# A change to a kernel

A Trainium2 kernel in raw Bass. Each change is traced through the code before it is run; then its result is given, and at the end why.

## The inputs

From the reference program:

~~~python
D_MODEL = 1024
BATCH = 1
SEQ = 1024
DEPTH = 2
N_MIXERS = 3
EPS = 1e-6
D_FF = 4 * D_MODEL
MLSTM_HEADS = 4
MLSTM_DV = D_MODEL // MLSTM_HEADS
MLSTM_DQK = MLSTM_DV // 2
MLSTM_CHUNK = 128
GATE_SOFTCAP = 15.0
MLSTM_QK = MLSTM_HEADS * MLSTM_DQK
MLSTM_IN = 2 * MLSTM_QK + 2 * D_MODEL + 2 * MLSTM_HEADS
DIFF_HEADS = 8
DIFF_DH = D_MODEL // (2 * DIFF_HEADS)
DIFF_DV = 2 * DIFF_DH
Q_BLOCK = 128
ROPE_THETA = 10000.0
SSD_INNER = 2 * D_MODEL
SSD_HEADDIM = 64
SSD_HEADS = SSD_INNER // SSD_HEADDIM
SSD_GROUPS = 8
SSD_STATE = 128
SSD_CONV = 4
SSD_CHUNK = 128
SSD_BC = SSD_GROUPS * SSD_STATE
SSD_CONV_DIM = SSD_INNER + 2 * SSD_BC
SSD_IN = SSD_INNER + SSD_CONV_DIM + SSD_HEADS
kernel_name = 'hybrid_mlstm_diffattn_ssd_trunk'
~~~

The reference program's inputs, by name, type and shape:

~~~text
x: float32 [1, 1024, 1024]
ln_mix: float32 [2, 1024]
ln_mlp: float32 [2, 1024]
w_up: float32 [2, 1024, 4096]
w_down: float32 [2, 4096, 1024]
ln_f: float32 [1024]
mlstm_w_in: float32 [1, 1024, 3080]
mlstm_b_gate: float32 [1, 8]
mlstm_norm: float32 [1, 1024]
mlstm_w_out: float32 [1, 1024, 1024]
diff_w_in: float32 [1, 1024, 3072]
diff_lam: float32 [1, 4, 64]
diff_norm: float32 [1, 128]
diff_w_out: float32 [1, 1024, 1024]
ssd_w_in: float32 [0, 1024, 6176]
ssd_conv_w: float32 [0, 4, 4096]
ssd_conv_b: float32 [0, 4096]
ssd_dt_bias: float32 [0, 32]
ssd_A_log: float32 [0, 32]
ssd_D: float32 [0, 32]
ssd_norm: float32 [0, 2048]
ssd_w_out: float32 [0, 2048, 1024]
~~~

## The kernel

This version passes the check below. Parts that the changes do not touch are left out, as marked.

~~~python
import math
import concourse.bass as bass
from concourse import mybir
from contextlib import ExitStack
import numpy as np
D = 1024
S = 1024
P = 128
NT = D // P
HALF = S // 2
NB = S // P
DFF = 4 * D
MH = 4
# ... lines 14 to 19 left out
PIECE = 2
# ... lines 21 to 43 left out
        self.engine, self.sem, self.base, self.n = engine, sem, 0, 0
    def link(self, ins):
        ins.then_inc(self.sem, 1)
        self.n += 1
        self.engine.wait_ge(self.sem, self.base + self.n)
# ... lines 49 to 59 left out
def trunk(nc, x, ln_mix, ln_mlp, w_up, w_down, ln_f, m_w_in, m_b, m_norm, m_w_out,
# ... lines 61 to 65 left out
    G_MIX = [1, 1 + 6 + 8]
    G_OUT = [G_MIX[0] + 6, G_MIX[1] + 24]
    MIX_UNITS = MH - 1
    PRODUCTS = 21
# ... lines 70 to 81 left out
    SECOND = [[2, 3], [0, 2]]
    LENT = [4, 5]
    IN_RING = [2, 2]
    BY_ACT = 1
# ... lines 86 to 129 left out
    def norm_at(e, half=1):
        return e + 1 + sum(e > by_halves or (e == by_halves and half == 1) for by_halves in (2, 4))
    B_LOADS = {}
    for slot in range(3):
# ... lines 134 to 137 left out
    for slot in range(3):
# ... lines 139 to 143 left out
    with ExitStack() as ctx:
        def sem(name):
            return ctx.enter_context(nc.semaphore(name))
        def sb(name, shape, dt=f32, stack=ctx):
            return stack.enter_context(nc.sbuf_tensor(name, shape, dt))
# ... lines 149 to 173 left out
        w_raw = sb("w_raw", [P, 2, NT, P])
        w_hi = sb("w_hi", [P, 2, NT, P], f32r)
        w_lo = sb("w_lo", [P, 2, NT, P], f32r)
# ... lines 177 to 187 left out
        one = ((hi_low, hi_high), (lo_low, lo_high))
        def piece(t, d, half):
# ... lines 190 to 192 left out
        with ExitStack() as s:
# ... lines 194 to 200 left out
            rows_hl = sb("rows_hl", [P, S], f32r, stack=s)
# ... lines 202 to 245 left out
        sc, gate_in, rows = sq, relu, flat(acc[:, :, :])
# ... lines 247 to 284 left out
        g_m = mo[0:MH, 1, 0]
# ... lines 286 to 293 left out
        aps = ctx.enter_context(nc.psum_tensor("aps", [P, 4, HALF], f32))
# ... lines 295 to 308 left out
        w_ld = [sem("w_ld0"), sem("w_ld1")]
        w_split = sem("w_split")
# ... lines 311 to 338 left out
        dve_chain, act_chain, pool_chain = sem("dve_chain"), sem("act_chain"), sem("pool_chain")
        lam_sums, lam_exp = sem("lam_sums"), sem("lam_exp")
        gate_act, gate_dve = sem("gate_act"), sem("gate_dve")
        gt_done, gates_ready = sem("gt_done"), sem("gates_ready")
        sel_ready, rb_done, nm_ready = sem("sel_ready"), sem("rb_done"), sem("nm_ready")
# ... lines 344 to 351 left out
        mx_done, mx_evac, mx_mid = sem("mx_done"), sem("mx_evac"), sem("mx_mid")
# ... lines 353 to 366 left out
        on_ready, y_act_hi = sem("on_ready"), sem("y_act_hi")
# ... lines 368 to 374 left out
        def _(sp):
            def load_panel(g, slot, src):
                if g is not None:
                    sp.wait_ge(w_split, g - 2)
                sp.dma_start(w_raw[:, slot], src).then_inc(w_ld[slot], 16)
# ... lines 380 to 393 left out
            def swap_halves(hd, j):
                sp.wait_ge(evac, 2 * (G_MIX[1] + 3 * hd + j + 1))
                for q, r in enumerate([32, 0, 96, 64]):
                    sp.dma_start(swap[32 * q:32 * q + 32, j], a_next[r:r + 32, j]).then_inc(swapped[j], 16)
            def swap_first(j, half):
                cut = slice(half * HALF, (half + 1) * HALF)
                sp.wait_ge(evac, 2 * (G_MIX[1] + j) + half + 1)
# ... lines 401 to 440 left out
            def save_x(t, i, role):
                for part in range(2):
                    sp.dma_start(xm[t][:, part], one[part][i - 1][:, tokens(role)].bitcast(f32)).then_inc(x21_saved if t == X21 else x1122_saved, 16)
# ... lines 444 to 456 left out
            def first_inputs():
                def panel(p):
                    base, step = MIX_COLS[p]
                    g = G_MIX[0] + p
# ... lines 461 to 491 left out
            def mix_loads(unit):
                first = PRODUCTS * unit
                for s in range(STAGES):
# ... lines 495 to 505 left out
                    if j < STAGES * MIX_UNITS:
                        sp.wait_ge(mx_done, first + 3 * s + 3)
                        load_operand(j)
                    if unit + 1 < MIX_UNITS and 2 <= s <= 5:
                        name, used = [("a12", 9), ("a11", 15), ("a21", 18), ("a22", 21)][s - 2]
                        sp.wait_ge(mx_lo, first + used)
                        load_raw(name, unit + 1)
            def mixer_loads(layer):
                def six(i, first=False):
                    g = G_MIX[layer] + 6 * i
                    for p in range(6):
                        col = (p % 3) * D + (2 * i + p // 3) * P
                        if not first:
# ... lines 519 to 528 left out
                        load_panel(g + p, (G_MIX[layer] + p) % 2, tiles(a_w, col))
                        if first and p == 5:
                            sp.wait_ge(act_ready, 32 * layer + 16)
                            sp.dma_start(hspill, h[:, :, :]).then_inc(spilled, 16)
                if layer == 0:
                    first_inputs()
                    for unit in range(MIX_UNITS):
# ... lines 536 to 541 left out
                if layer == 0:
                    sp.wait_ge(mx_lo, PRODUCTS * (MIX_UNITS - 1) + 15)
                for p in range(2):
                    g = G_OUT[layer] + p
# ... lines 546 to 551 left out
                def out_weights(p):
                    load_panel(G_OUT[layer] + p, (G_OUT[layer] + p) % 2, tiles(w, p * P))
                for t in range(NT):
                    if t == IN_RING[layer]:
# ... lines 556 to 564 left out
                    done = first_reloaded if t < IN_RING[layer] else reloaded[t >= EARLY[layer]]
# ... lines 566 to 568 left out
                sp.wait_ge(half_done, 2 * (G_OUT[layer] + 3))
# ... lines 570 to 593 left out
            def mlp_loads(layer):
# ... lines 595 to 600 left out
                sp.wait_ge(w_split, G_OUT[layer] + 7)
                load_a("a12u", up_block(layer, 0, 1, 2))
                sp.wait_ge(half_done, 2 * (G_OUT[layer] + 8))
# ... lines 604 to 659 left out
        def _(pool):
            nc.gpsimd.memset(w_raw[:, 0], 0.0).then_inc(const_ok, 1)
# ... lines 662 to 673 left out
                                    fill=NEG, base=0, pattern=[[-1, P]],
                                    channel_multiplier=1).then_inc(const_ok, 1)
            elsewhere = [0]
            def low_part(g, slot, high, value):
                pool.wait_ge(high, value)
                for t in range(0, NT, PIECE):
                    last = nc.gpsimd.tensor_tensor(w_lo[:, slot, t:t + PIECE], w_raw[:, slot, t:t + PIECE],
# ... lines 681 to 692 stand in the diff
                    last = nc.gpsimd.tensor_tensor(hi[:, cut], w_raw[:, slot, cut],
                                                   ones[:, :].unsqueeze(1).broadcast_to([P, piece, P]), ALU.mult)
                last.then_inc(pool_chain, 1)
                pool.wait_ge(pool_chain, 4 + g - elsewhere[0])
                for cut in cuts:
                    last = nc.gpsimd.tensor_tensor(lo[:, cut], w_raw[:, slot, cut],
                                                   hi[:, cut].bitcast(f32), ALU.subtract)
                last.then_inc(w_split, 1)
            split(1, 1, 1, first=True, piece=PIECE)
            split(2, 0, 1)
            def pairs(start, end):
# ... lines 704 to 709 stand in the diff
                    if layer == 1:
                        pool.wait_ge(half_done, 2 * G_OUT[layer])
                        pool.wait_ge(on_ready, AH - 1)
                    else:
                        pool.wait_ge(mx_done, PRODUCTS * MIX_UNITS)
                elif layer == 1:
                    pool.wait_ge(rot_ready, 2 * AH)
                for t in range(start, end):
                    if layer == 0:
                        pool.wait_ge(y_out, 4 * (t * P // MV + 1))
                    else:
                        pool.wait_ge(oy_out, 2 * (t + 1))
                    for half in range(2):
                        cuts = [slice(c, c + PIECE * P) for c in range(0, HALF, PIECE * P)]
# ... lines 724 to 730 stand in the diff
                                last = nc.gpsimd.tensor_tensor(
                                    piece(hi, t, half)[:, cut].rearrange("p (b c) -> p b c", c=P),
                                    y.rearrange("p (b c) -> p b c", c=P),
                                    ones[:, :].unsqueeze(1).broadcast_to([P, PIECE, P]), ALU.mult)
                            last.then_inc(y_early_hi, 1)
                            pool.wait_ge(y_early_hi, early_at(layer, t, half) - 2 * IN_RING[0])
                        for cut in cuts:
                            y = h[:, t, half * HALF + cut.start:half * HALF + cut.stop]
                            last = nc.gpsimd.tensor_tensor(piece(lo, t, half)[:, cut], y,
                                                           piece(hi, t, half)[:, cut].bitcast(f32), ALU.subtract)
                        last.then_inc(y_early, 1)
            def rotate(hd, j):
                x, partner = a_next[:, j], swap[:, j]
                pool.wait_ge(swapped[j], 64 * hd + 64)
                cuts = [slice(c, c + PIECE * P) for c in range(0, S, PIECE * P)]
# ... lines 746 to 753 left out
            def rotate_first(j):
                x, partner = a_next[:, j], swap[:, j]
                for half in range(2):
                    pool.wait_ge([first_swapped, swapped][half][j], 64)
                    done = first_rot if half == 0 else pool_rot
                    cuts = [slice(c, c + PIECE * P) for c in range(half * HALF, (half + 1) * HALF, PIECE * P)]
# ... lines 760 to 767 left out
            def attention_head(i, a, more=True, first=False):
                g = 3 * (a + 1) + G_MIX[1]
                for p in range(3):
                    if first and p < 2:
# ... lines 772 to 774 left out
                    if first and p == 1:
                        pool.wait_ge(w_split, G_MIX[1] + 3)
                    if more and not (first and p == 0):
                        split(g + p + 6 * i, (g + p) % 2, (g + p + 1) // 2 + 3 * i, piece=PIECE)
# ... lines 779 to 809 left out
            def combine_x(t, q):
# ... lines 811 to 824 left out
                for n in range(2):
                    for c in range(0, HALF, PIECE * P):
                        cut = slice(c, c + PIECE * P)
                        last = nc.gpsimd.tensor_tensor(dst[:, n, cut], a[:, n, cut], b[:, n, cut], ALU.subtract)
                last.then_inc(t_raw, 1)
            def weight_sums(unit):
                before = PRODUCTS * (unit - 1)
# ... lines 832 to 849 left out
            def first_sum(unit, n):
                pool.wait_ge(mx_lo, PRODUCTS * unit + n + 1)
                pool.wait_ge(mx_sum, sum_at(unit, "s2", n))
                by_cuts(mraw["a11"][:, n], s2_raw[:, n], mraw["a11"][:, n], ALU.add).then_inc(mx_sum, 1)
            def scaled(unit, i, role, n, ready, value):
                pool.wait_ge(ready, value)
                dst, half = mix_block(unit, i, role, n), tokens(role)
                for c in range(0, HALF, PIECE * P):
                    cut = slice(c, c + PIECE * P)
                    last = nc.gpsimd.tensor_tensor(dst[:, cut], dst[:, cut], rstd_bc[:, half, cut], ALU.mult)
                last.then_inc(mx_fin, 1)
            def mix_unit(unit):
                for n in range(3):
                    first_sum(unit, n)
                for n in range(3):
                    scaled(unit, 1, 1, n, mx_evac, PRODUCTS * unit + 3 + n + 1)
                if unit == MIX_UNITS - 1:
                    split_early(0, 0, IN_RING[0])
                for n in range(3):
                    scaled(unit, 1, 2, n, mx_mid, 3 * unit + n + 1)
                for n in range(3):
                    scaled(unit, 2, 2, n, mx_evac, PRODUCTS * unit + 15 + n + 1)
                if unit + 1 < MIX_UNITS:
# ... lines 873 to 875 left out
            split(3, 1, 2, piece=PIECE)
            combine_x(T2, 0)
            split(4, 0, 2, piece=PIECE)
            combine_x(T2, 1)
            split(5, 1, 3, piece=PIECE)
            combine_x(T3, 0)
            split(6, 0, 3, piece=PIECE)
# ... lines 883 to 885 left out
            weight_sums(0)
            for unit in range(MIX_UNITS):
                mix_unit(unit)
            for layer in range(2):
                g = G_OUT[layer]
                if layer == 1:
                    split(g, 1, (g + 1) // 2, piece=PIECE)
# ... lines 893 to 899 stand in the diff
                pool.wait_ge(y_early, early_at(layer, EARLY[layer] - 1, 1))
                split(g + 2, 1, (g + 3) // 2, free=2 * g, piece=PIECE, to=third)
                split(g + 3, 0, (g + 3) // 2, piece=PIECE)
                split(g + 4, 1, (g + 5) // 2, free=2 * (g + 1) + 1, piece=PIECE)
                split(g + 5, 0, (g + 5) // 2, piece=PIECE)
                pairs(g + 6, g + 8)
                mlp(layer)
                if layer == 0:
                    elsewhere[0] += 4
                    pool.wait_ge(cs_ld, 32)
                    attention_head(0, 0, first=True)
# ... lines 911 to 917 left out
        def _(pe):
            def half_panel(g, slot, half, hi, lo, ready=None, base=0, hooks={}, order=range(NT), taken=None, weights=None):
                wh, wl = (w_hi[:, slot], w_lo[:, slot]) if weights is None else weights
                if half == 0:
                    pe.wait_ge(w_split, g)
                pe.wait_ge(evac, 2 * g + half - 1 if taken is None else taken)
                for n, k in enumerate(order):
                    if ready is not None:
                        pe.wait_ge(ready, base + emitted(k, half) + 1)
                    rh, rl = piece(hi, k, half), piece(lo, k, half)
                    nc.tensor.matmul(dps[:, half], wh[:, k], rh, start=(n == 0), stop=False)
                    nc.tensor.matmul(dps[:, half], wl[:, k], rh, start=False, stop=False)
                    last = nc.tensor.matmul(dps[:, half], wh[:, k], rl, start=False,
                                            stop=(n == NT - 1))
                    if n in hooks:
                        hooks[n]()
                last.then_inc(half_done, 1)
            def dense(x_in, g0, slot0, start, end):
                for u in range(start, end):
                    p, half, k = u // 16, (u // 8) % 2, u % 8
                    g, slot = g0 + p, (slot0 + p) % 2
                    if k == 0:
                        if half == 0:
                            pe.wait_ge(w_split, g)
                        pe.wait_ge(evac, 2 * g + half - 1)
                    rh, rl = (piece(t, k, half) for t in x_in)
                    nc.tensor.matmul(dps[:, half], w_hi[:, slot, k], rh, start=(k == 0), stop=False)
                    nc.tensor.matmul(dps[:, half], w_lo[:, slot, k], rh, start=False, stop=False)
                    last = nc.tensor.matmul(dps[:, half], w_hi[:, slot, k], rl, start=False, stop=(k == NT - 1))
# ... lines 947 to 978 left out
            def first_panels(g, e):
                half_panel(g, g % 2, 0, *one, act_ready, 16 * e, order=HIGH_FIRST)
                half_panel(g, g % 2, 1, *one, act_ready, 16 * e, order=HIGH_FIRST,
                           hooks={1: lambda: broadcast_half(e, 0), 5: lambda: second_half_sums(e)})
                half_panel(g + 1, (g + 1) % 2, 0, *one, hooks={2: lambda: broadcast_half(e, 1)})
                half_panel(g + 1, (g + 1) % 2, 1, *one)
            def panels(g, slot0, n, hi, lo, ready=None, base=0, skip=0):
                for p in range(skip, n):
                    for half in range(2):
                        half_panel(g + p, (slot0 + p) % 2, half, hi, lo,
                                   ready if p == 0 else None, base)
# ... lines 990 to 1027 left out
            def half_product(layer, unit, s, q, hook=None, first=None):
                up = unit % 2 == 0
                g = stage_of(unit, s)
                slot, ring = (2 * g + q) % 3, b_ring[g % 3]
# ... lines 1032 to 1035 left out
                for n in range(2):
                    for k in range(4):
# ... lines 1038 to 1043 left out
                        wh, wl = A_HI[slot][:, 2 * k + n], A_LO[slot][:, 2 * k + n]
# ... lines 1045 to 1050 left out
                    if first is not None and n == 0:
                        last.then_inc(first, 1)
# ... lines 1053 to 1090 left out
            def out_tile(layer, half, k):
                g, slot, (hi, lo) = G_OUT[layer], G_OUT[layer] % 2, y_parts(layer)
                rh, rl = piece(hi, k, half), piece(lo, k, half)
                nc.tensor.matmul(dps[:, half], w_hi[:, slot, k], rh, start=(k == 0), stop=False)
                nc.tensor.matmul(dps[:, half], w_lo[:, slot, k], rh, start=False, stop=False)
                return nc.tensor.matmul(dps[:, half], w_hi[:, slot, k], rl, start=False, stop=(k == NT - 1))
            def first_tile(layer, half, k):
                if k == half == 0:
                    pe.wait_ge(w_split, G_OUT[layer])
                    if layer == 0:
                        pe.wait_ge(mx_evac, PRODUCTS * MIX_UNITS)
                    else:
                        pe.wait_ge(evac, 2 * G_OUT[layer])
# ... lines 1104 to 1109 left out
            def second_tiles(layer, half, start, end):
                g, (hi, lo) = G_OUT[layer] + 1, y_parts(layer)
                slot, to = g % 2, aps[:, SECOND[layer][half]]
                if half == start == 0:
                    pe.wait_ge(w_split, g)
                for k in range(start, end):
                    rh, rl = piece(hi, k, half), piece(lo, k, half)
                    nc.tensor.matmul(to, w_hi[:, slot, k], rh, start=(k == 0), stop=False)
                    nc.tensor.matmul(to, w_lo[:, slot, k], rh, start=False, stop=False)
                    last = nc.tensor.matmul(to, w_hi[:, slot, k], rl, start=False, stop=(k == NT - 1))
# ... lines 1120 to 1126 left out
            def other_panels(layer):
                g, y = G_OUT[layer], y_parts(layer)
                half_panel(g + 2, g % 2, 0, *y, taken=2 * g + 1, weights=third)
                half_panel(g + 2, g % 2, 1, *y, taken=2 * g + 3, weights=third)
                half_panel(g + 3, (g + 1) % 2, 0, *y)
                half_panel(g + 3, (g + 1) % 2, 1, *y)
                with pe.Fori(2, 4) as i:
                    panels(g + 2 * i, g % 2, 2, *y)
            def sum_pair(p):
                pe.wait_ge(sq_added, p + 1)
                for j in range(NB):
                    first = p == 0 and j == 0
                    last = nc.tensor.matmul(mps[:, 0, j:j + 1], squares_of(2 * p)[:, j // 4, (j % 4) * P:(j % 4 + 1) * P],
                                            ones[:, 0:1], start=first, stop=True, skip_group_check=not first)
                last.then_inc(ss_done if p == NT // 2 - 1 else sq_summed, 1)
            pe.wait_ge(const_ok, 4)
            for s in range(NT + 2):
# ... lines 1144 to 1158 left out
                if s >= 2:
# ... lines 1160 to 1162 left out
                    for half in range(2):
                        pe.wait_ge(act_ready, 2 * d + half + 1)
                        rh, rl = (piece(v, d, half) for v in one)
                        if d > 0:
                            nc.tensor.matmul(dps[to, half], w_hi[:, 0, d, to], rl, start=False, stop=False)
                        last = nc.tensor.matmul(dps[both, half], w_hi[:, 0, d, both], rh, start=(d == 0),
                                                stop=(d == NT - 1))
                        if d == 0:
                            nc.tensor.matmul(dps[to, half], w_hi[:, 0, d, to], rl, start=False, stop=False)
# ... lines 1172 to 1175 left out
            half_panel(G_MIX[0], G_MIX[0] % 2, 0, *one, hooks={3: lambda: broadcast_rstd(0)})
            half_panel(G_MIX[0], G_MIX[0] % 2, 1, *one)
            def gate_transposes():
                pe.wait_ge(gate_act, 2)
# ... lines 1180 to 1183 left out
            def broadcast_rows(hd):
                pe.wait_ge(sel_ready, hd + 1)
                for j in range(2):
                    for half in range(2):
                        last = nc.tensor.matmul(aps[:, 2 * j + half], sel[:, j], rows_hl[:, half * HALF:(half + 1) * HALF],
                                                start=True, stop=True)
                last.then_inc(rb_done, 1)
            def mix_steps(unit, start, end):
                for step in range(start, end):
                    n, k = PRODUCTS * unit + step // 4, step % 4
                    j = n // 3
                    to, hi, lo = mix_bank(n), mix_slot(w_hi, n), mix_slot(w_lo, n)
# ... lines 1196 to 1207 left out
                    if k == 3:
                        last.then_inc(mx_done, 1)
            def mlstm_chunks(hd, feed, early=lambda s, half: None):
                keys, vals, queries = mixed(hd)
                pe.wait_ge(nm_ready, hd + 1)
                for s in range(NB + 1):
                    if s < NB:
                        c, n, b = s, 8 * hd + s, s % 2
                        tok = slice(c * P, (c + 1) * P)
                        if c == 0:
                            if hd == 0:
                                pe.wait_ge(evac, 2 * (G_MIX[0] + 4))
# ... lines 1220 to 1249 left out
            def mlstm_core(hd, feed):
                feed(12)
                mlstm_chunks(hd, feed)
                for j in range(2):
                    pe.wait_ge(hy_ready, 2 * hd + j + 1)
                    for c in range(NB):
                        last = nc.tensor.transpose(aps[:, 2 * j + c // 4, (c % 4) * P:(c % 4 + 1) * P],
# ... lines 1257 to 1264 stand in the diff
                feed = Feed(lambda u, v: mix_steps(hd, u, v), 4 * PRODUCTS)
                mlstm_core(hd, feed)
                feed(10)
                broadcast_rows(hd + 1)
                feed(4 * PRODUCTS)
            def last_y(half, j, to):
                n = 2 * half + j + 1
# ... lines 1272 to 1296 left out
            def scores(hd, m, first=False):
                n = 8 * hd + m
                w = max(P * (m + 1), 2 * P)
                if m == 4 and not first:
                    pe.wait_ge(oy_out, 2 * hd)
                for c in range(2):
                    if m > 0 or not first:
# ... lines 1304 to 1312 left out
            def attention_start(hd, feed=lambda n: None, first=False):
                pe.wait_ge(q_repeated, 64 * hd + 64)
                pe.wait_ge(qk_ready, hd + 1)
                scores(hd, 0, first)
                feed(FEED)
                pe.wait_ge(evac, 2 * (G_MIX[1] + 3 * hd + 3))
                if not first:
# ... lines 1320 to 1352 left out
            def attention_first(hd, feed, first=False, early=lambda j: None):
                feed(FEED_AT[0][0])
                early(0)
                scores(hd, 1, first)
                feed(FEED_AT[1][0])
                early(1)
                if not first:
# ... lines 1360 to 1362 left out
            def attention_rest(hd, feed, early, plan=FEED_AT, first=False):
                for s in range(2, NB + 1):
                    if s < NB:
                        scores(hd, s, first)
# ... lines 1367 to 1371 left out
            first_panels(G_MIX[1], 2)
            panels(G_MIX[1], G_MIX[1] % 2, 4, *one, skip=2)
            def head_feed(i, a, total=FEED):
                g = G_MIX[1] + 3 * (a + 1) + 1
                return Feed(lambda u, v: dense(one, g + 6 * i, g % 2, u, v), total)
# ... lines 1377 to 1390 left out
            attention_start(0, first=True)
            attention_first(0, head_feed(0, 0), first=True)
# ... lines 1393 to 1425 left out
            def last_sums(squares, first=False):
                for j in range(4):
                    last = nc.tensor.matmul(aps[:, 1, 4 + j:5 + j], squares[:, j * P:(j + 1) * P], ones[:, 0:1],
                                            start=(first and j == 0), stop=True,
                                            skip_group_check=not (first and j == 0))
# ... lines 1431 to 1433 left out
            last_sums(acc[:, 1], first=True)
# ... lines 1435 to 1442 left out
        def _(act):
# ... lines 1444 to 1449 left out
            for j in range(2):
                act.dma_start(w_raw[:, 0, :, 32 * j:32 * j + MH],
# ... lines 1452 to 1456 left out
            def emit(e, d, half, n, ready, value):
# ... lines 1458 to 1462 left out
                if half == tokens(1):
                    last = nc.scalar.activation(b_ring[d // 4][:, 0, d % 4], src, ACT.Copy,
# ... lines 1465 to 1467 left out
            def second_high_part(layer):
                g = G_OUT[layer] + 1
                act.wait_ge(w_ld[0], 16 * (g // 2))
                if layer == 0:
                    act.wait_ge(mx_done, PRODUCTS * MIX_UNITS)
                else:
                    act.wait_ge(half_done, 2 * (g - 1))
                nc.scalar.activation(w_hi[:, 0], w_raw[:, 0], ACT.Copy).then_inc(second_hi, 1)
            def split_y(layer):
                for half in range(2):
# ... lines 1478 to 1481 left out
                    for t in range(EARLY[layer], NT):
                        cut = slice(half * HALF, (half + 1) * HALF)
                        nc.scalar.activation(piece(one[0], t, half), h[:, t, cut], ACT.Copy).then_inc(ysplit, 1)
# ... lines 1485 to 1493 left out
            def a_split(layer, unit, j):
# ... lines 1495 to 1512 left out
                elif a >= 1:
                    act.wait_ge(half_done, 2 * (G_OUT[layer] + 6 + a))
                nc.scalar.activation(kt_view(A_HI[a % 3]), half_of(RAW[name], q), ACT.Copy).then_inc(a_hi, 1)
            def b_split(layer, unit, s, q):
# ... lines 1517 to 1522 left out
                if unit == 0:
                    if s == 2 and IN_RING[layer]:
                        act.wait_ge(half_done, 2 * (G_OUT[layer] + NT))
# ... lines 1526 to 1528 left out
                    if s == 5:
                        for n in range(2):
                            d = 4 + 2 * q + n
                            last = nc.scalar.activation(to[:, n], h_block(2, 2, q)[:, n], ACT.Copy,
# ... lines 1533 to 1537 left out
                else:
# ... lines 1539 to 1548 left out
                    last = nc.scalar.activation(to, tiles_of(src, q), ACT.Copy)
                last.then_inc(b_hi, 1)
            def minuend(layer, q):
                for n in range(2):
                    d = 2 * q + n
                    last = nc.scalar.activation(a22d[:, d], h_block(1, 2, q)[:, n], ACT.Copy,
                                                scale=gain[:, ROW[2 * layer + 1], d:d + 1])
                last.then_inc(x12_ready, 1)
            def copy_out(layer, unit, s, q):
                act.wait_ge(hs_done, half_stage(layer, unit, s, q))
                if s == 0:
                    nc.scalar.activation(tiles_of(h11, q), x_bank(q), ACT.Copy).then_inc(p1_read, 1)
                elif s == 2:
                    nc.scalar.activation(tiles_of(h22, q), z_bank(q), ACT.Copy).then_inc(p5_read, 1)
                elif s == 3:
                    nc.scalar.activation(tiles_of(h12, q), x_bank(q), ACT.Copy).then_inc(u2_read, 1)
# ... lines 1565 to 1571 left out
            def last_emit(layer, n):
# ... lines 1573 to 1585 left out
                else:
                    to = piece(one[0], d, half)
# ... lines 1588 to 1595 left out
                nc.scalar.activation(to, h[:, d, cut], ACT.Copy,
# ... lines 1597 to 1662 left out
            def first_high_part(n):
                g = G_MIX[1] + n
                act.wait_ge(w_ld[g % 2], 16 * ((g + 1) // 2))
# ... lines 1666 to 1669 left out
                nc.scalar.activation(w_hi[:, g % 2], w_raw[:, g % 2], ACT.Copy).then_inc(first_hi, 1)
# ... lines 1671 to 1680 left out
            def out_half(n, j):
# ... lines 1682 to 1685 left out
                nc.scalar.activation(fout[:, n, j * HALF:(j + 1) * HALF], out_bank(n, j), ACT.Copy,
# ... lines 1687 to 1691 left out
            def last_scale_of(n):
                nc.scalar.activation(h[:, 2 + n, HALF:S], h[:, 2 + n, HALF:S], ACT.Copy,
# ... lines 1694 to 1698 left out
            for d in range(NT):
                cuts = [slice(0, HALF), slice(HALF, S)]
                act.wait_ge(xt_done, d + 1)
                nc.scalar.activation(h[:, d, cuts[1]], aps[:, 2 * (d % 2) + 1], ACT.Copy).then_inc(x_copied, 1)
                for half in range(2):
                    act.wait_ge([xt_copied, x_copied][half], d + 1)
                    nc.scalar.activation(piece(one[0], d, half), h[:, d, cuts[half]], ACT.Copy,
# ... lines 1706 to 1713 left out
            def scale_x(d):
                act.wait_ge(low_spilled if d < 4 else spilled, 16)
                act.wait_ge(act_ready, 16)
                nc.scalar.activation(h[:, d], h[:, d], ACT.Copy, scale=gain[:, ROW[0], d:d + 1]).then_inc(t_scaled, 1)
            def high_of_t(t, q):
# ... lines 1719 to 1724 left out
                nc.scalar.activation(t_hi_at(t, q), t_raw_at(t, q), ACT.Copy).then_inc(t_hi, 1)
            def mix_high(n):
                unit, s, i = n // PRODUCTS, n % PRODUCTS // 3, n % 3
                if n < 4:
                    act.wait_ge(half_done, 12 if n < 2 else 14)
                else:
                    act.wait_ge(mx_done, n - 3)
# ... lines 1732 to 1737 left out
                nc.scalar.activation(mix_slot(w_hi, n), mix_weight(n), ACT.Copy).then_inc(mx_hi, 1)
            def mix_highs(unit, start, end):
                for step in range(start, end):
                    n = PRODUCTS * unit + step // 4
                    if step % 4 == 3 and n + 4 < PRODUCTS * MIX_UNITS:
# ... lines 1743 to 1751 left out
            nc.scalar.activation(g_li, g_ti, ACT.Copy, scale=CAP).then_inc(gate_act, 1)
# ... lines 1753 to 1761 left out
            nc.scalar.activation(g_out[64:64 + MH], g_akey, ACT.Exp).then_inc(gate_act, 1)
            ch.link(nc.scalar.activation(rows[32:32 + MH], g_astate, ACT.Exp, scale=-1.0))
            nc.scalar.activation(rows_hl[32:32 + MH], rows[32:32 + MH], ACT.Copy)
            nc.scalar.activation(rows_hl[0:MH], g_m, ACT.Copy, scale=-1.0).then_inc(gate_act, 1)
            act.wait_ge(gates_ready, 1)
            def ring_highs():
                act.wait_ge(p_ready, 8 * (MH - 1))
                for t in range(IN_RING[0]):
                    act.wait_ge(y_out, 4 * (t * P // MV + 1))
                    for half in range(2):
                        nc.scalar.activation(y_parts(0)[0](t, half), h[:, t, half * HALF:(half + 1) * HALF],
                                             ACT.Copy).then_inc(y_act_hi, 1)
            def gate_out(hd):
                if hd == 0:
                    act.wait_ge(evac, 2 * (G_MIX[0] + 6))
# ... lines 1777 to 1779 left out
            def mlstm_core(hd, feed):
# ... lines 1781 to 1786 left out
                for s in range(NB + 1):
                    if s < NB:
# ... lines 1789 to 1792 left out
                        if c < NB - 1:
                            nc.scalar.activation(kw[:, b], aps[:, b, 0:P], ACT.Copy, scale=cols[:, 2, c, ds(hd, 1)])
                        nc.scalar.activation(vt[:, b, 0:MV], aps[:, b, P:3 * P], ACT.Copy).then_inc(v_ready, 1)
# ... lines 1796 to 1798 left out
                                             bias=cols[:, 0, c, ds(hd, 1)]).then_inc(e_ready, 1)
                        feed(3)
                        if hd == 0 and s in (2, 3):
                            for q in range(2):
                                high_of_t(T3 if s == 2 else T4, q)
                    if s >= 1:
                        c, n, b = s - 1, 8 * hd + s - 1, (s - 1) % 2
                        act.wait_ge(n_done, n + 1)
# ... lines 1807 to 1818 stand in the diff
                                         bias=cols[:, 0, c, hd:hd + 1]).then_inc(e_ready, 1)
                decay(0)
                for s in range(NB + 1):
                    if s < NB:
                        c, n, b = s, 8 * hd + s, s % 2
                        act.wait_ge(a_done, n + 1)
                        if c >= 2:
                            act.wait_ge(n_done, n - 1)
                        if c < NB - 1:
                            nc.scalar.activation(kw[:, b], aps[:, b, 0:P], ACT.Copy, scale=cols[:, 2, c, hd:hd + 1])
                        nc.scalar.activation(vt[:, b, 0:MV], aps[:, b, P:3 * P], ACT.Copy).then_inc(v_ready, 1)
# ... lines 1830 to 1833 left out
                    if s >= 1:
                        c, n, b = s - 1, 8 * hd + s - 1, (s - 1) % 2
                        act.wait_ge(n_done, n + 1)
                        nc.scalar.activation(hn[:, c], aps[:, 2 + b, 0:MV + 1], ACT.Copy)
# ... lines 1838 to 1843 left out
            for hd in range(MH - 1):
                mlstm_core(hd, Feed(lambda u, v: mix_highs(hd, u, v), 4 * PRODUCTS))
            mlstm_last()
            split_y(0)
            emissions(1, G_OUT[0])
# ... lines 1849 to 1853 left out
            def split_q(hd, c):
                if c == 0:
                    act.wait_ge(rot_ready, 2 * hd + 1)
                nc.scalar.activation(q_hi[MAP[c], c], a_next[MAP[c], 0], ACT.Copy).then_inc(qk_hi, 1)
            def split_k(hd):
                act.wait_ge(rot_ready, 2 * hd + 2)
                for c in range(2):
                    nc.scalar.activation(k_st[MAP[c], c], a_next[MAP[c], 1], ACT.Copy).then_inc(qk_hi, 1)
# ... lines 1862 to 1870 left out
            def attention_start(hd):
                exponentials(hd, 0)
                act.wait_ge(vt_done, hd + 1)
                for j in range(2):
                    last = nc.scalar.activation(vtok[:, 4 * j:4 * j + 4],
                                                mps[:, j].rearrange("p (n d) -> p n d", d=P), ACT.Copy)
                last.then_inc(vt_ready, 1)
            def step(hd, s, more=False, follows=True):
                m, n = s - 1, 8 * hd + s - 1
                for t in range(BATCHES[m]):
# ... lines 1881 to 1885 left out
                    nc.scalar.activation(at[:, 3 * t:3 * t + k],
                                         mps[:, u % 2, 0:k * P].rearrange("p (n d) -> p n d", d=P),
                                         ACT.Copy).then_inc(t_out, 1)
# ... lines 1889 to 1897 left out
                nc.scalar.activation(o8[:, m], mps[:, 0, 3 * P:4 * P], ACT.Copy,
# ... lines 1899 to 1904 left out
            def early_highs(t):
                act.wait_ge(oy_out, 2 * (t + 1))
                if t < IN_RING[1]:
                    act.wait_ge(rot_ready, 2 * AH)
                else:
                    act.wait_ge(half_done, 2 * G_OUT[1])
                hi, _ = y_parts(1)
                for half in range(2):
                    nc.scalar.activation(piece(hi, t, half), h[:, t, half * HALF:(half + 1) * HALF],
                                         ACT.Copy).then_inc(y_act_hi, 1)
# ... lines 1915 to 1933 left out
            emissions(3, G_OUT[1])
# ... lines 1935 to 1946 left out
        def _(dve):
            ch = Chain(dve, dve_chain)
            def emit(e, d, half, n):
                cut = slice(half * HALF, (half + 1) * HALF)
                dve.wait_ge(emit_hi, n + 1)
                if e == 0:
                    nc.vector.scalar_tensor_tensor(piece(one[1], d, half), h[:, d, cut], gain[:, ROW[e], d:d + 1],
                                                   piece(one[0], d, half).bitcast(f32), ALU.mult,
# ... lines 1955 to 2003 left out
            def split_y(layer, halves=(0, 1)):
                hi, lo = one
                for half in halves:
                    for t in range(EARLY[layer], NT):
# ... lines 2008 to 2010 left out
                        nc.vector.tensor_tensor(piece(lo, t, half), h[:, t, cut],
                                                piece(hi, t, half).bitcast(f32),
                                                ALU.subtract).then_inc(hid_ready, 1)
            def out_product(layer):
                g, e = G_OUT[layer], 2 * layer + 1
# ... lines 2016 to 2022 left out
                for d in range(2, NT):
                    late = d >= EARLY[layer]
                    done = sum(LATE[:layer + 1]) if late else sum(EARLY[:layer + 1]) - sum(IN_RING[:layer + 1])
# ... lines 2026 to 2031 left out
                    for half in range(2):
                        add_h(G_OUT[layer] + d, d, half)
# ... lines 2034 to 2274 left out
            def first_low_part(n):
                slot = (G_MIX[1] + n) % 2
                dve.wait_ge(first_hi, n + 1)
                nc.vector.tensor_tensor(w_lo[:, slot], w_raw[:, slot], w_hi[:, slot].bitcast(f32),
                                        ALU.subtract).then_inc(w_split, 1)
            def last_emit(layer, n):
# ... lines 2281 to 2290 left out
                else:
                    nc.vector.scalar_tensor_tensor(piece(one[1], d, half), h[:, d, cut], gain[:, ROW[e], d:d + 1],
                                                   piece(one[0], d, half).bitcast(f32), ALU.mult,
# ... lines 2294 to 2307 left out
            for s in range(NT + 1):
# ... lines 2309 to 2314 left out
                if s == 1:
                    used = slice(0, 32 + MH)
                    dve.wait_ge(gate_ld, 32)
                    ch.link(nc.vector.tensor_copy(w_hi[:, 0, :, 0:64], w_raw[:, 0, :, 0:64]))
                    nc.vector.tensor_tensor(w_hi[:, 0, :, 64:96 + MH], w_raw[:, 0, :, used],
                                            w_hi[:, 0, :, used].bitcast(f32), ALU.subtract).then_inc(gate_split, 1)
# ... lines 2321 to 2333 left out
            def mlstm_takes(hd, start, end):
                dsts = [m_in[:, 0], m_in[:, 1], m_in[:, 2], m_in[:, 3], mo[:, 0, 0], mo[:, 0, 1]]
                for u in range(start, end):
                    if u % 8 == 7:
                        dst, half = dsts[u // 16], (u // 8) % 2
                        take(G_MIX[0] + u // 16, half, dst[:, half * HALF:(half + 1) * HALF])
# ... lines 2340 to 2344 left out
            def mix_low(n):
                dve.wait_ge(mx_hi, n + 1)
                nc.vector.tensor_tensor(mix_slot(w_lo, n), mix_weight(n), mix_slot(w_hi, n).bitcast(f32),
                                        ALU.subtract).then_inc(mx_lo, 1)
            def mix_evac(unit, n):
                at, s, i = PRODUCTS * unit + n, n // 3, n % 3
                bank = mix_bank(at)
                c11, c12, c21, c22 = (mix_block(unit, r, c, i) for r, c in ((1, 1), (1, 2), (2, 1), (2, 2)))
                dve.wait_ge(mx_done, at + 1)
# ... lines 2354 to 2377 left out
            def mix_steps(unit, start, end):
                for step in range(start, end):
                    if step % 4 == 3:
# ... lines 2381 to 2388 left out
                        for m in ahead:
                            if PRODUCTS * unit + m < PRODUCTS * MIX_UNITS:
                                mix_low(PRODUCTS * unit + m)
# ... lines 2392 to 2405 left out
            nc.vector.memset(rows_hl[:, :].bitcast(f32), 0.0)
# ... lines 2407 to 2409 left out
            mlstm_takes(0, 0, 16)
            dve.wait_ge(gate_act, 1)
# ... lines 2412 to 2418 left out
            ch.link(nc.vector.tensor_tensor(g_g, g_li, g_nb, ALU.add))
            mlstm_takes(0, 16, 24)
            for c in range(NB):
                if c == 4:
                    mlstm_takes(0, 32, 40)
                ch.link(nc.vector.tensor_tensor_scan(out=g_m[:, chunk[c]], data0=g_g[:, chunk[c]],
                                                     data1=g_g[:, chunk[c]], initial=mst[:, c:c + 1],
# ... lines 2426 to 2432 stand in the diff
                if c == 1:
                    mlstm_takes(0, 24, 32)
                nc.vector.tensor_scalar(g_akey[:, chunk[c]], g_g[:, chunk[c]], g_m[:, end], None,
                                        ALU.subtract)
            nc.vector.tensor_tensor(g_afloor, g_nb, g_m, ALU.subtract).then_inc(gate_dve, 1)
            def select_rows(hd):
                nc.vector.tensor_scalar(sel[:, 0], ones[:, :], selc[:, ds(hd, 1)], None, ALU.mult)
                nc.vector.tensor_scalar(sel[:, 1], ones[:, :], selc[:, ds(hd + 32, 1)], None,
                                        ALU.mult).then_inc(sel_ready, 1)
# ... lines 2442 to 2444 left out
                    nc.vector.tensor_tensor(nm[:, half].rearrange("p (n l) -> p n l", l=P),
                                            aps[:, half].rearrange("p (n l) -> p n l", l=P),
                                            mask_sl[:, :].unsqueeze(1).broadcast_to([P, 4, P]), ALU.add)
                for half in range(2):
                    last = nc.vector.tensor_copy(sc[:, half], aps[:, 2 + half])
                last.then_inc(nm_ready, 1)
            mlstm_takes(0, 6 * 8, 7 * 8)
# ... lines 2452 to 2469 stand in the diff
            mlstm_takes(0, 10 * 8, 11 * 8)
            low_of_t(T2, 0)
            mlstm_takes(0, 11 * 8, 6 * 16)
            mix_low(2)
            low_of_t(T2, 1)
            def mlstm_core(hd, feed):
                queries = mixed(hd)[2]
                if hd == 0:
                    dve.wait_ge(evac, 2 * (G_MIX[0] + 4))
# ... lines 2479 to 2508 left out
                                                           ALU.add).then_inc(st_ready, 1)
                        feed(2 if s < NB else 4)
                dve.wait_ge(num_out, 8 * hd + 8)
                den = hn[:, :, MV]
                v, t = scratch(mps[:, 0], MV + 8)
                ch.link(nc.vector.tensor_copy(v, den))
                ch.link(nc.vector.tensor_tensor(v, v, den, ALU.mult))
# ... lines 2516 to 2526 stand in the diff
                    dve.wait_ge(low_spilled, 16)
                    dve.wait_ge(spilled, 16)
                    for t in (T1, T3, T4):
                        dve.wait_ge(t_saved[t], 64)
                    dve.wait_ge(t2_lo_saved, 32)
                for half in range(2):
                    for j in range(2):
# ... lines 2534 to 2538 left out
            for hd in range(MH - 1):
                feed = Feed(lambda u, v: mix_steps(hd, u, v), 4 * PRODUCTS)
                mlstm_core(hd, feed)
                select_rows(hd + 1)
                feed(10)
                take_rows(hd + 1)
                feed(4 * PRODUCTS)
# ... lines 2546 to 2570 left out
            def mlstm_last():
# ... lines 2572 to 2618 left out
                dve.wait_ge(first_reloaded, 16 * IN_RING[0])
                add_h(G_OUT[0], 0, 0)
# ... lines 2621 to 2630 left out
            def attention_takes(p0, j0, start, end):
                for u in range(start, end):
                    if u % 8 == 7:
                        p, half = u // 16, (u // 8) % 2
                        j = (j0 + p) % 3
                        take(G_MIX[1] + p0 + p, half, a_next[:, j, half * HALF:(half + 1) * HALF],
# ... lines 2637 to 2771 left out
            dve.wait_ge(first_reloaded, 16 * sum(IN_RING))
            add_h(G_OUT[1], 0, 0)
# ... lines 2774 to 2817 left out
~~~

## The check

Each version is built for the chip and then run in the instruction-level simulator with its race detector on. The run must end, and the outputs must be finite and agree with the reference within bounds. A version can fail by a data race, a semaphore race, a deadlock, NaN or inf, wrong values, a read of memory that it has not written, or a refusal by the build. The simulator fills memory that was never written with NaN and refuses most reads of bytes that still belong to an earlier tile.

## Change 1, to the kernel above

~~~diff
--- before.py
+++ after.py
@@ -681,12 +681,10 @@
                                                    w_hi[:, slot, t:t + PIECE].bitcast(f32), ALU.subtract)
                 last.then_inc(w_split, 1)
                 elsewhere[0] += 1
-            def split(g, slot, use, first=False, piece=NT, free=None, to=None, mixed_before=False):
+            def split(g, slot, use, first=False, piece=NT, free=None, to=None):
                 hi, lo = (w_hi[:, slot], w_lo[:, slot]) if to is None else to
                 pool.wait_ge(w_ld[slot], 16 * use)
-                if mixed_before:
-                    pool.wait_ge(mx_done, PRODUCTS * MIX_UNITS)
-                elif not first:
+                if not first:
                     pool.wait_ge(half_done, 2 * (g - 1) if free is None else free)
                 cuts = [slice(t, t + piece) for t in range(0, NT, piece)]
                 for cut in cuts:
@@ -704,6 +702,13 @@
                 with pool.Fori(0, (end - start) // 2) as i:
                     split(start + 2 * i, 1, i + (start + 1) // 2)
                     split(start + 1 + 2 * i, 0, i + (start + 1) // 2)
+            def first_out_low(g):
+                pool.wait_ge(y_act_hi, 2 * IN_RING[0] + 1)
+                for t in range(0, NT, PIECE):
+                    last = nc.gpsimd.tensor_tensor(w_lo[:, 1, t:t + PIECE], w_raw[:, 1, t:t + PIECE],
+                                                   w_hi[:, 1, t:t + PIECE].bitcast(f32), ALU.subtract)
+                last.then_inc(w_split, 1)
+                elsewhere[0] += 1
             def split_early(layer, start, end):
                 hi, lo = y_parts(layer)
                 if start > 0:
@@ -724,7 +729,7 @@
                         if layer == 0 and t < IN_RING[0]:
                             pool.wait_ge(y_act_hi, 2 * t + half + 1)
                         elif layer == 1 and t >= BY_ACT:
-                            pool.wait_ge(y_act_hi, 2 * (IN_RING[0] + t - BY_ACT) + half + 1)
+                            pool.wait_ge(y_act_hi, 2 * (IN_RING[0] + t - BY_ACT) + half + 2)
                         else:
                             for cut in cuts:
                                 y = h[:, t, half * HALF + cut.start:half * HALF + cut.stop]
@@ -893,7 +898,7 @@
                 if layer == 1:
                     split_early(layer, 0, IN_RING[layer])
                 if layer == 0:
-                    split(g, 1, (g + 1) // 2, mixed_before=True)
+                    first_out_low(g)
                 split_early(layer, IN_RING[layer], EARLY[layer] - 1)
                 low_part(g + 1, 0, second_hi, layer + 1)
                 split_early(layer, EARLY[layer] - 1, EARLY[layer])
@@ -1257,8 +1262,10 @@
                                                    hn[:, c, j * P:(j + 1) * P], ident[:, :])
                 last.then_inc(hy_done, 1)
             panels(G_MIX[0], G_MIX[0] % 2, 4, *one, skip=1)
+            half_panel(G_MIX[0] + 4, (G_MIX[0] + 4) % 2, 0, *one)
             gate_transposes()
-            panels(G_MIX[0], G_MIX[0] % 2, 5, *one, skip=4)
+            half_panel(G_MIX[0] + 4, (G_MIX[0] + 4) % 2, 1, *one)
+            pe.wait_ge(gates_ready, 1)
             broadcast_rows(0)
             panels(G_MIX[0], G_MIX[0] % 2, 6, *one, skip=5)
             for hd in range(MH - 1):
@@ -1807,12 +1814,19 @@
                         nc.scalar.activation(hn[:, c], aps[:, 2 + b, 0:MV + 1], ACT.Copy)
                         nc.scalar.activation(flat(relu[:, :, :])[:, b * MV:(b + 1) * MV], aps[:, 2 + b, 0:MV], ACT.Square,
                                              scale=(0.5 / MV) ** 0.5, accum_out=small[:, 3, c:c + 1]).then_inc(num_out, 1)
-                        if hd == MH - 2 and s == NB:
-                            ring_highs()
-                        feed(2 if s < NB else 4 * PRODUCTS)
+                        if s < NB:
+                            feed(2)
+                        else:
+                            feed(4)
+                            if hd == MH - 2:
+                                ring_highs()
+                            feed(4 * PRODUCTS)
             def mlstm_last():
                 hd = MH - 1
                 gate_out(hd)
+                act.wait_ge(w_ld[1], 16 * ((G_OUT[0] + 1) // 2))
+                act.wait_ge(mx_done, PRODUCTS * MIX_UNITS - 1)
+                nc.scalar.activation(w_hi[:, 1], w_raw[:, 1], ACT.Copy).then_inc(y_act_hi, 1)
                 act.wait_ge(nm_ready, hd + 1)
                 def decay(c):
                     nc.scalar.activation(em[:, c % 2], nm[:, c // 4, (c % 4) * P:(c % 4 + 1) * P], ACT.Exp,
@@ -2426,7 +2440,7 @@
                                                      op0=ALU.max, op1=ALU.max))
                 end = slice((c + 1) * P - 1, (c + 1) * P)
                 ch.link(nc.vector.tensor_tensor(mst[:, c + 1:c + 2], g_m[:, end], g_nb[:, end], ALU.subtract))
-                if c == 6:
+                if c == 5:
                     mlstm_takes(0, 40, 48)
                 nc.vector.tensor_scalar(g_astate[:, chunk[c]], g_m[:, chunk[c]], mst[:, c:c + 1], None,
                                         ALU.subtract)
@@ -2452,18 +2466,19 @@
             low_of_t(T1, 0)
             mlstm_takes(0, 7 * 8, 4 * 16)
             low_of_t(T1, 1)
+            dve.wait_ge(gate_act, 3)
+            nc.vector.tensor_tensor(rows_hl[96:96 + MH], rows[32:32 + MH], rows_hl[32:32 + MH].bitcast(f32), ALU.subtract)
+            ch.link(nc.vector.scalar_tensor_tensor(rows_hl[64:64 + MH], g_m, -1.0, rows_hl[0:MH].bitcast(f32),
+                                                   ALU.mult, ALU.subtract))
+            select_rows(0)
+            mlstm_takes(0, 4 * 16, 4 * 16 + 8)
             dve.wait_ge(gt_done, 1)
             for q in range(3):
                 last = nc.vector.tensor_copy(cols[:, q], aps[:, 0:2].rearrange("p a (c r) -> p (a c) r", r=P)
                                              [:, :, 32 * q:32 * q + MH])
             ch.link(last)
             nc.vector.memset(small[:, 0, 0:1], 0.0).then_inc(gates_ready, 1)
-            dve.wait_ge(gate_act, 3)
-            nc.vector.tensor_tensor(rows_hl[96:96 + MH], rows[32:32 + MH], rows_hl[32:32 + MH].bitcast(f32), ALU.subtract)
-            ch.link(nc.vector.scalar_tensor_tensor(rows_hl[64:64 + MH], g_m, -1.0, rows_hl[0:MH].bitcast(f32),
-                                                   ALU.mult, ALU.subtract))
-            select_rows(0)
-            mlstm_takes(0, 4 * 16, 5 * 16)
+            mlstm_takes(0, 4 * 16 + 8, 5 * 16)
             take_rows(0)
             mix_low(0)
             mix_low(1)
@@ -2516,11 +2531,12 @@
                 ch.link(nc.vector.tensor_tensor(v, v, cols[:, 1, :, ds(hd, 1)].rearrange("p a b -> p (a b)"), ALU.max))
                 ch.link(nc.vector.scalar_tensor_tensor(v, v, 0.5 * EPS, small[:, 3], ALU.mult, ALU.add))
                 ch.link(rsqrt_of_twice(v, small[:, 10], t))
+                feed(4)
                 for j in range(2):
                     part = hn[:, :, j * P:(j + 1) * P]
                     nc.vector.tensor_tensor(part, part, small[:, 10].unsqueeze(2).broadcast_to([P, NB, P]),
                                             ALU.mult).then_inc(hy_ready, 1)
-                feed(12)
+                feed(8)
                 dve.wait_ge(hy_done, hd + 1)
                 dve.wait_ge(sig_ready, hd + 1)
                 if hd == 0:
~~~

### Trace

1. Hunks in order.
 - Pool `split` loses `mixed_before`.
 - New Pool `first_out_low` reads w_raw/w_hi slot 1, writes w_lo slot 1, waits y_act_hi 5, increments w_split and raises `elsewhere`.
 - The layer 1 y_act_hi wait goes up by one.
 - Layer 0 calls `first_out_low(g)`.
 - PE splits panel 5 around `gate_transposes` and adds a gates_ready wait.
 - ACT feeds 4 steps before `ring_highs`.
 - ACT `mlstm_last` writes w_hi slot 1.
 - DVE takes 40..48 at c == 5.
 - DVE moves the rows_hl work, `select_rows(0)` and take 64..72 ahead of the cols copies.
 - DVE splits feed(12) into 4 and 8 around hy_ready.

2. Is w_hi slot 1 free when ACT writes it? PRODUCTS * MIX_UNITS = 63, so ACT waits mx_done 62, which covers products 0..61. Product 62 may still run. `mix_high` waits half_done 12 for n < 2 and 14 for n = 2, 3. Panel g uses slot g % 2; panel 5 (slot 1) ends at half_done 12 and panel 6 (slot 0) at 14. With the reuse distance of four in `mx_done, n - 3`, residues 0 and 1 lie in slot 1, and 2 and 3 in slot 0. 60 and 61 give 0 and 1 (slot 1), while 62 gives 2 (slot 0). The wait at 62 frees exactly slot 1. The body of `mix_slot` is left out; this reading rests on those waits, and `second_high_part(0)`, which takes slot 0, waits for the full 63.

3. Is w_lo slot 1 free for Pool? Its last readers are products 60 and 61 and its last writer is DVE `mix_low(61)`, which precedes product 61. Pool waits `y_act_hi, 2 * IN_RING[0] + 1` = 5, and ACT's fifth increment follows mx_done 62, so both are ordered.

4. Is w_raw slot 1 loaded? G_OUT[0] = 1 + 6 = 7, and ACT waits w_ld[1] >= 16 * 4 = 64. Slot 1 loads are panels 1, 3, 5, 7, four of them. The next load of that slot, panel 9, waits w_split 7, which comes from `first_out_low` after both readers. The instruction attaches its increment to the activation itself, and has the same form as the one in `second_high_part`; SBUF f32 to f32r on ACT is legal.

5. Counts of y_act_hi. `ring_highs` gives 2 tiles x 2 halves = 4, the new copy makes 5. Layer 1 `early_highs` starts at t = 1: its halves give 6 and 7. The Pool wait for t = 1, half 0 is 2 * (2 + 1 - 1) + 0 + 2 = 6, and half 1 gives 7; t = 2 gives 8. Layer 0 waits 1..4 are unaffected. All printed increments come from ACT, whose queue is strict FIFO. Other waiters, if any, stand in lines left out.

6. Counts of pool_chain and w_split. The old split(7) added one to each. The new function adds one to w_split only and raises `elsewhere[0]`, so split(9) waits `4 + g - elsewhere[0]` with one subtracted more, matching the missing increment. `low_part` keeps the same convention. PE `first_tile` waits w_split 7 and gets it from the new increment.

7. What went with the removed Pool wait mx_done 63? `split_early(0, 2, ...)` has `pool.wait_ge(mx_done, PRODUCTS * MIX_UNITS)` of its own, and `low_part(8)` waits second_hi, behind mx_done 63 on ACT. PE's output tiles wait mx_evac 63. Nothing printed loses its guard.

8. Can ACT's new waits in `mlstm_last` block? PE ends unit 2 with `feed(10)`, `broadcast_rows(3)`, `feed(4 * PRODUCTS)`, before the last head. ACT has already fed all highs, and DVE runs `select_rows(3)`, feed(10), take_rows(3) and the rest of its feed. Pool's scaled calls need DVE evacuations only. None waits for ACT's last head. SP's load of panel 7 waits mx_lo 57, also met; lines 546 to 551 are left out, so an extra wait there is not visible.

9. `ring_highs` after feed(4). ACT has fed 12 + 3 * 8 + 2 * 7 = 50 steps, so the four new ones are 50..53. Step 51 makes n = 16 of the unit and waits for 13 products of it. PE feeds 12 before the chunks and more in lines left out. Pool may sit in `split_early(0, 0, 2)` at y_act_hi 1; ACT needs p_ready 24 and y_out 4, both behind DVE work already done. No printed edge goes from Pool's blocked place back to those four steps.

10. DVE feed(4) before hy_ready. If PE waits hy_ready before a product that DVE now evacuates, that is a cycle. The printed final DVE feed is 4, with 2 for each earlier step; assuming 12 before the chunks and the same 3 per chunk as on ACT, DVE is at 12 + 24 + 14 + 4 = 54 and goes to 58. Step 55 evacuates product 13, needing PE at 56. PE's chunk feeds are left out; if they come to 54, PE has 12 + 54 = 66 before its hy_ready wait, the point DVE reached with the old feed(12). No cycle appears. The small[:, 10] write is closed by its `ch.link`; v and t are no longer needed, and feed(8) keeps the total at 12.

11. Gate order on PE. Panel 5 half 0 waits w_split 5 and evac 9. Evac counts: the gate panel gives 2, products p0..p3 bring 10, so 9 is p3's half 0, take 48..56, and DVE makes it with no need of gt_done. PE then waits gate_act 2, transposes, and runs half 1 at evac 10.

12. DVE side. It waits gate_act 3, which ACT posts before its `gates_ready` wait. Take 64..72 needs panel 5 half 0, issued before the transposes. Then gt_done, the cols copies and gates_ready. PE runs half 1, waits gates_ready, and broadcasts; take 72..80 finds half 1 done. The chain closes without a cycle.

13. `broadcast_rows(0)` writes aps banks 0..3, and DVE reads `aps[:, 0:2]` into cols. Earlier sel_ready came after that read; now it comes first. `pe.wait_ge(gates_ready, 1)` orders it, since the memset follows `ch.link(last)` and the copies complete in order on the strict FIFO queue.

14. Take 64..72 writes mo[:, 0, 0], first half, possibly before the transposes. Does a gate row live there? g_m is `mo[0:MH, 1, 0]`, another plane. The placement of g_out and the other rows is in lines left out, so this remains a risk rather than a finding. Moving take 40..48 from c = 6 to c = 5 writes m_in[:, 2] half 1, whose first half is taken at c = 4; PE reaches it freely.

15. Weighing: every printed count agrees, and the slot arithmetic for mx_done 62 is exact. The riskiest new access is ACT's write of w_hi slot 1 while product 62 may run, closed by `act.wait_ge(mx_done, PRODUCTS * MIX_UNITS - 1)`. Residual risk: where the gate rows live, and the hidden feeds. A pass is expected.

Verdict before the run: it passes the check (chance of passing: 80 in 100).

### Result

The version passed the check. It also gave the right result on a Trainium2 chip.

## Why change 1 passed

A near version failed with a data race:

~~~text
PsumBankConflict: PSUM bank conflict (core 0): PE WRITE(aps) and the earlier DVE READ(aps) both use PSUM bank 2, partitions 0-31, and nothing orders them: the earlier instruction is DVE instruction #121 and engine PE is only synchronized with DVE instructions through #117.
Prior Instruction I-15372 : DVE TensorCopy out=[dt.float32@cols_set+64:[[96, 128], [1, 32]]] in=[dt.float32@aps_set+64:[[2048, 128], [128, 8], [1, 4]]]  update:S[dve_chain]++1
[cut]
~~~

From that version to this one:

~~~diff
--- before.py
+++ after.py
@@ -1266,4 +1266,5 @@
             gate_transposes()
             half_panel(G_MIX[0] + 4, (G_MIX[0] + 4) % 2, 1, *one)
+            pe.wait_ge(gates_ready, 1)
             broadcast_rows(0)
             panels(G_MIX[0], G_MIX[0] % 2, 6, *one, skip=5)
~~~

The weakest place is PSUM behind `aps[:, 0:2]`. DVE copies it into `cols`, and PE's `broadcast_rows(0)` then overwrites `aps[:, 2 * j + half]`, all four banks.

Before this change `select_rows(0)` stood after those copies, so `pe.wait_ge(sel_ready, hd + 1)` also covered them on DVE's in-order queue. Now `select_rows(0)` runs first. `sel_ready` and PE's other earlier waits no longer reach the copies. The added `pe.wait_ge(gates_ready, 1)` does: `gates_ready` rises on the memset after `ch.link(last)`.

The near version lacks only that line. Its message names the DVE copy reading `aps_set+64`, the `q = 2` copy, as #121, with PE synchronized only through #117. Counting back over three copies and one take, #117 is likely the second instruction of `select_rows(0)`. The PE instruction is not named; it is likely a `broadcast_rows(0)` matmul.

The added wait makes no cycle. PE has issued the transposes and panel 5 half 1 before it, and the copies need `gt_done` and, before that, `gate_act` 3, which ACT posts before its own `gates_ready` wait, and the take of panel 5 half 0.

The deciding rule is the message's bank-conflict rule. The Trainium skill's PSUM page agrees: two engines on one bank and quadrant at once raise an error, so accesses must be semaphore-guarded. The near version on the chip: not run.

The trace in hindsight. The forecast was right. Step 13 decided it: `sel_ready` now precedes the read, and `gates_ready` orders the overwrite. Steps 11 and 12 showed that the wait closes no cycle. Step 15 ranked the `w_hi` slot 1 write as riskiest, while the near run broke at step 13's place.



Step 2 rested on the unseen `mix_slot`, step 5 on the unseen calls of `early_highs`, step 9 on unseen `p_ready` increments, step 10 on assumed DVE and PE feeds, and step 14 on unseen gate rows. The passing run settles those doubts for this version in the simulator; the chip run gave the right result as well.

To carry over. When a semaphore's increment moves ahead of other work on its engine, list the later accesses that its waiters used to be ordered behind, and check that another wait now covers each, PSUM banks about to be overwritten included.
